# A change to a kernel

A Trainium2 kernel in raw Bass. Each change is traced through the code before it is run; then its result is given, and at the end why.

## The inputs

From the reference program:

~~~python
D_MODEL = 1024
BATCH = 1
SEQ = 128
DEPTH = 1
DEC_BATCH = 1
DEC_SEQ = 256
PAST_LEN = 128
GRID_W = 64
EPS = 1e-6
N_MOD = 6
A_HEADS = 8
A_HEAD_DIM = 64
A_V_DIM = 2 * A_HEAD_DIM
A_QK_W = A_HEADS * 2 * A_HEAD_DIM
A_V_W = A_HEADS * A_V_DIM
Q_BLOCK = 128
ROPE_BASE = 10000.0
S_INNER = 2 * D_MODEL
S_HEADDIM = 64
S_HEADS = S_INNER // S_HEADDIM
S_GROUPS = 4
S_HPG = S_HEADS // S_GROUPS
S_STATE = 128
S_CONV = 3
S_CHUNK = 128
S_CONV_CH = S_INNER + 2 * S_GROUPS * S_STATE
N_EXPERTS = 16
EC_FACTOR = 2
D_FF = 2 * D_MODEL
IN_SIZES = (A_QK_W, A_QK_W, A_V_W, S_INNER, S_CONV_CH, 2 * S_HEADS, 2 * D_MODEL)
IN_SPLIT = tuple(sum(IN_SIZES[:i + 1]) for i in range(len(IN_SIZES) - 1))
IN_WIDTH = sum(IN_SIZES)
kernel_name = 'hybrid_diffattn_ssd_ec_diffusion_step'
~~~

The reference program's inputs, by name, type and shape:

~~~text
x_prompt: float32 [1, 128, 1024]
x_sample: float32 [1, 256, 1024]
cache_k: float32 [1, 1, 128, 8, 128]
cache_v: float32 [1, 1, 128, 8, 128]
state_ssd: float32 [1, 1, 2, 32, 64, 128]
c: float32 [1, 1024]
c_ctx: float32 [1024]
w_ada: float32 [1, 1024, 6144]
b_ada: float32 [1, 6144]
g_pre_mix: float32 [1, 1024]
g_post_mix: float32 [1, 1024]
g_pre_ffn: float32 [1, 1024]
g_post_ffn: float32 [1, 1024]
w_in: float32 [1, 1024, 10304]
lam_q1: float32 [1, 64]
lam_k1: float32 [1, 64]
lam_q2: float32 [1, 64]
lam_k2: float32 [1, 64]
w_subln: float32 [1, 128]
conv_w: float32 [1, 3, 3072]
conv_b: float32 [1, 3072]
dt_bias: float32 [1, 2, 32]
a_log: float32 [1, 2, 32]
d_skip: float32 [1, 32]
w_ssd_norm: float32 [1, 2048]
w_o_attn: float32 [1, 1024, 1024]
w_o_ssd: float32 [1, 2048, 1024]
w_out: float32 [1, 1024, 1024]
w_router: float32 [1, 1024, 16]
w_gate: float32 [1, 16, 1024, 2048]
w_up: float32 [1, 16, 1024, 2048]
w_down: float32 [1, 16, 2048, 1024]
~~~

## The kernel

This version passes the check below. Parts that the changes do not touch are left out, as marked.

~~~python
import math
from contextlib import ExitStack
import numpy as np
import concourse.bass as bass
from concourse import mybir
F32 = mybir.dt.float32
U32 = mybir.dt.uint32
ALU = mybir.AluOpType
ACT = mybir.ActivationFunctionType
AX = mybir.AxisListType
P = 128
NT = 3
NTOK = NT * P
D = 1024
KT = D // P
EPS = 1e-6
CW = 512
A_HEADS, A_HD, A_VD = 8, 64, 128
S_INNER, S_HEADS, S_HD, S_GROUPS, S_STATE = 2048, 32, 64, 4, 128
S_HPG = S_HEADS // S_GROUPS
NE, CAP_P, CAP_S, D_FF = 16, 16, 32, 2048
CAP = CAP_P + CAP_S
HALF = P // 2
GE = 4
# ... lines 25 to 30 left out
FF_SLOTS = 6
C_ID, C_ON, C_TF, C_TB, C_COS, C_SIN, C_IO, C_END = 0, 128, 256, 384, 512, 768, 1024, 1026
HEAD_ORDER = np.arange(P).reshape(2, 2, 2, A_HD // 4).transpose(0, 2, 1, 3).reshape(P)
ADA_ORDER = (0, 2, 1, 3, 4, 5, 6, 7, 8, 9, 10, 11)
V_A, V_B, V_DT, V_AL, V_DS, V_END = 0, 96, 209, 273, 337, 369
def mixer_chunks():
    todo = [(("ada", n), "w_ada", ADA_ORDER[n] * CW, 0, slot) for n, slot in enumerate((0, 1, "a", "b"))]
    ring = [(("x", 4), "w_in", B0, 0), (("x", 5), "w_in", C0, 0)]
    for g in range(S_GROUPS):
# ... lines 40 to 55 stand in the diff
def by_partition(block):
    return block.reshape(KT, P, -1).transpose(1, 0, 2).reshape(P, -1)
def lay_out_small(inputs):
    def col(name):
        return np.asarray(inputs[name], np.float32).reshape(-1, P).T
    def row(name):
# ... lines 62 to 73 left out
def lay_out_weights(inputs):
# ... lines 75 to 80 left out
    gate, up, down = (np.asarray(inputs[n])[0] for n in ("w_gate", "w_up", "w_down"))
# ... lines 82 to 123 left out
        self.eng, self.sem, self.n = eng, sem, 0
# ... lines 125 to 129 left out
def build(nc, t_in, t_out, consts, scratch):
    ctx = ExitStack()
    with ctx:
        arena = ctx.enter_context(nc.sbuf_tensor("arena", [P, 53184], F32))
        psum = ctx.enter_context(nc.psum_tensor("psum", [P, 8, 512], F32))
        sems = {}
        def sem(name):
            if name not in sems:
                sems[name] = ctx.enter_context(nc.semaphore(name))
            return sems[name]
        def at(kib, *shape):
            n = int(np.prod(shape))
            off = int(kib * 256)
            assert off + n <= 53184, (kib, shape)
            v = arena[:, off:off + n]
            if len(shape) == 1:
                return v
            names = "abcd"[:len(shape)]
            return v.rearrange(f"p ({' '.join(names)}) -> p {' '.join(names)}",
                               **{k: s for k, s in zip(names[1:], shape[1:])})
        slots = [at(16 * s, KT, CW) for s in range(FF_SLOTS)]
        slot_pairs = [at(32 * s, 2, KT * CW) for s in range(FF_SLOTS // 2)]
        cst = at(96, C_END)
        ident, tri_f, tri_b = cst[:, C_ID:C_ID + P], cst[:, C_TF:C_TF + P], cst[:, C_TB:C_TB + P]
        ones = cst[:, C_ON:C_ON + P]
# ... lines 155 to 163 left out
        vec_a, vec_b = vecs[:, V_A:V_B], vecs[:, V_B:V_DT]
        dt_bias, a_neg, d_skip = vecs[:, V_DT:V_AL], vecs[:, V_AL:V_DS], vecs[:, V_DS:V_END]
        cond = at(109, KT, 32)
        mod = small(48, 2)
# ... lines 168 to 171 left out
        free_after_ssd = sm[0]
# ... lines 173 to 178 left out
        h1T = at(110, KT, NTOK)
        mergedT = at(122, KT, NTOK)
# ... lines 181 to 205 left out
        gsT = at(192.25, KT, NTOK)
# ... lines 207 to 210 left out
        gaT = at(190, KT, NTOK)
# ... lines 212 to 214 left out
        prob = at(71, 2, 2, NTOK)
        amix = at(77, 2, NTOK)
        aT = at(80, 2, NTOK)
        o_sb = at(83, 4, P)
        o_junk = at(85, P)
        proj_tmp = at(86, 2, NTOK)
        x = at(110, NT, D)
        hT = at(122, 16, HALF)
        xe = at(126, KT, HALF)
        wr, wr_scaled = at(free_after_ssd, KT, NE), at(free_after_ssd + 0.5, 2, KT, NE)
        wr_shift, wr_bias = at(free_after_ssd + 1.5, 2, KT, NE), at(free_after_ssd + 2.5, 2, NE)
        l_bias = at(free_after_ssd + 2.625, 2, NE)
        lg, affin = at(free_after_ssd + 2.75, NT, NE), at(free_after_ssd + 3, NT, NE)
# ... lines 228 to 231 left out
        early_6, early_7a, early_7b = at(178, KT, CW), at(194, 6, CW), at(130, 2, CW)
# ... lines 233 to 242 left out
        sq_out = at(166, D)
        ysq_out = at(162, 2, CW)
# ... lines 245 to 251 stand in the diff
        diag = at(203.75, 2, 4, P)
# ... lines 253 to 259 stand in the diff
        chunk_no = {c[0]: n for n, c in enumerate(MIXER_CHUNKS)}
        chunk_slot = [c[4] for c in MIXER_CHUNKS]
        slot_load = [chunk_slot[:n].count(s_) for n, s_ in enumerate(chunk_slot)]
        last_in_slot = [max([m for m in range(n) if chunk_slot[m] == s_], default=None) for n, s_ in enumerate(chunk_slot)]
        AT = {}
        units = [(g, t) for g in range(S_GROUPS) for t in range(NT)]
        def beside(g, t):
            if g + 1 < S_GROUPS:
                return [[("x", g + 1, 0), ("x", g + 1, 1)], [("x", g + 1, 2), ("x", g + 1, 3), ("z", g + 1, 0)],
                        [("z", g + 1, 1), ("z", g + 1, 2)]][t]
# ... lines 270 to 283 stand in the diff
        beside_experts = {(n // 6, n % 6): p for n, p in enumerate(pieces, 4)}
        n_dispatch = len(beside_experts)
# ... lines 286 to 291 left out
        def place(n):
            if n == 15:
                return "ff_early6", 2, early_6
            s_, count = ((n - 9) % FF_SLOTS, 2) if n < 15 else ((n - 16) % FF_SLOTS, 3)
# ... lines 296 to 306 left out
        def _(pe):
            n_p, n_x, n_f, n_t = [0], [0], [0], [0]
            x_ring = [4, 4, 0]
            AT["chunk_end"] = {}
            def p_written():
                pe.wait_ge(sem("p_free"), n_p[0])
            def x_written():
                pe.wait_ge(sem("x_free"), n_x[0])
            def p_bank(k=1):
                n = n_p[0]
                n_p[0] += k
                if n + k > 4:
                    pe.wait_ge(sem("p_free"), n + k - 4)
                return psum[:, n % 4] if k == 1 else None
            def p_done(mm):
                mm.then_inc(sem("p_ready"), 1)
            def x_bank():
                n = n_x[0]
                n_x[0] += 1
                first, size, since = x_ring
                if n - since >= size:
                    pe.wait_ge(sem("x_free"), n - size + 1)
                return psum[:, first + (n - since) % size]
            def x_ring_is(first, size):
                x_written()
                x_ring[:] = first, size, n_x[0]
            def x_done(mm):
                mm.then_inc(sem("x_ready"), 1)
            def chunk(*key):
                n = chunk_no[key]
                slot = chunk_slot[n]
                pe.wait_ge(sem(f"w_in_slot{slot}"), 16 * (slot_load[n] + 1))
                return weight_slot[slot]
            def chunk_used(key, signal="p_ready", value=None):
                AT["chunk_end"][chunk_no[key]] = (signal, n_p[0] if value is None else value)
            def cm_tile(key, ct, src=None, by_block=False):
                src = h1T if src is None else src
# ... lines 344 to 364 left out
            def ada(n, b):
                w = chunk("ada", n)
                for k in range(KT):
                    q = k % 4
                    mm = pe.matmul(b[32 * q:32 * q + 32, :], cond[:, k, :], w[:, k, :], start=k < 4, stop=k >= 4,
                                   tile_position=(0, 32 * q))
                return mm
            def ada_cm(j):
# ... lines 373 to 382 stand in the diff
                ada_at.append(("p_free", n_p[0]))
            ada_at = []
            AT["ada_x"] = []
# ... lines 386 to 416 left out
            for ts in ((0,), (1, 2)):
                b = p_bank()
                for i, t in enumerate(ts):
                    for k in range(KT):
                        mm = pe.matmul(b[:, i * 64:(i + 1) * 64], h1T[:, k, t * P:(t + 1) * P], dt_w[:, k, :],
                                       start=k == 0, stop=k == KT - 1)
                p_done(mm)
# ... lines 424 to 429 stand in the diff
            for t in range(NT):
                transposes([BC[:, g, TOK[t]:TOK[t] + P] for g in range(4)])
            btm_at = n_x[0]
# ... lines 433 to 487 left out
                        pe.wait_ge(sem("x_free"), btm_at)
# ... lines 489 to 514 left out
                        pe.wait_ge(sem("x_free"), hT1_at)
# ... lines 516 to 524 left out
            pe.wait_ge(sem("x_free"), cm_at[5])
            for j in range(2):
                n0 = n_p[0]
                p_bank(4)
                for k2 in range(2):
# ... lines 530 to 532 left out
                    key = ("o_ssd", 2 * j + k2)
                    w = chunk(*key)
                    for ct in range(4):
# ... lines 536 to 539 left out
                        if k2 == 1:
                            p_done(mm)
                    if k2 == 1:
                        chunk_used(key)
# ... lines 544 to 578 stand in the diff
            assert n_p[0] % 2 == 0
            AT["attn"] = n_p[0]
            pe.wait_ge(sem("p_free"), AT["v"])
# ... lines 582 to 585 left out
            def scores(i):
                h, t = pairs[i]
                k0, kn = (0, P) if t == 0 else (P, NTOK)
# ... lines 589 to 608 left out
            for i in range(NA + 2):
                if i + 1 < NA:
                    if pairs[i + 1][1] == 0:
                        pe.wait_ge(sem("f_free"), ropes[2 * pairs[i + 1][0] + 1])
# ... lines 613 to 622 left out
                if i >= NA:
                    ct = i - NA
# ... lines 625 to 627 left out
                    pe.wait_ge(sem("x_free"), o_at[NA - 4])
                    out_of_attn(ct, range(KT - 1))
                if 1 <= i <= NA:
                    h, t = pairs[i - 1]
                    pe.wait_ge(sem("x_free"), aT_at[i - 1])
# ... lines 633 to 637 left out
                    x_done(mm)
                if 2 <= i <= NA + 1:
# ... lines 640 to 649 stand in the diff
                x_done(pe.matmul(b[:, :], ones, diag[:, n % 2].rearrange("p q r -> p (q r)"), start=True, stop=True))
            AT["oTa"] = n_x[0]
            AT["aT_last"] = aT_at[-1]
            x_ring_is(4, 4)
            for j in range(2):
                for ct in range(4 * j, 4 * j + 4):
                    if ct >= 2:
                        n = n_p[0]
                        p_bank()
# ... lines 659 to 679 left out
                        pe.wait_ge(sem("x_free"), x2_at[t, k // 4])
# ... lines 681 to 684 left out
            def mixer_out(t, j, between={}):
                w_o = chunk("out", j)
                n = 2 * TILES.index(t) + j
                if n >= 4:
                    pe.wait_ge(sem("yg_ready"), n - 3)
# ... lines 690 to 712 left out
            def sample_part(b, q, k):
                for t in (1, 2):
                    mm = pe.matmul(b[:, q * P:(q + 1) * P], x[:, t, k * P:(k + 1) * P], S0_s[:, t - 1, :],
                                   start=t == 1, stop=t == 2)
# ... lines 717 to 726 stand in the diff
            x_to_cm(0, 0)
# ... lines 728 to 734 stand in the diff
            for q in range(2):
                mm = sample_part(first_bank, q, q)
# ... lines 737 to 749 left out
            for half in range(2):
                b = p_bank() if half else x_bank()
                for q in range(4):
# ... lines 753 to 758 stand in the diff
            pe.wait_ge(sem("pads_zero"), 3)
            def piece(kind, n):
                number = piece_no[kind, n]
# ... lines 762 to 792 left out
            def combine(g, half):
# ... lines 794 to 799 left out
                for n, t in enumerate(TILES):
                    bank = combine_banks(g)[half][n]
# ... lines 802 to 807 left out
            def first_expert():
                x_in = xe0[:, :, 0, :]
# ... lines 810 to 815 left out
                for c in range(EC):
# ... lines 817 to 822 left out
                    elif c < 6:
                        pe.wait_ge(sem(f"ff_slot{c}"), 16)
                        w = slots[c]
                    else:
                        name, count, w = place(c)
# ... lines 828 to 834 stand in the diff
                        j, up = (c - 8) // 2, c % 2
                        bank, src, k0 = 5 + j, hT, KT * up
                    opens, closes = c < 8 or not up, c < 8 or up
# ... lines 838 to 851 left out
                    if c < 8:
                        mm.then_inc(sem("gu_ready" if up else "ff_used"), 1)
                        if up and j:
                            h_to_cm(j - 1)
                    else:
                        mm.then_inc(sem(f"d_ready{j}" if up else "ff_used"), 1)
                    if up:
                        piece_after(0, c // 2)
            def unit(m):
                if m >= FIRST_PAIR:
                    p, count = pair_place(m)
                    pe.wait_ge(sem(f"ff_pair{p}"), 16 * count)
                    return slots[2 * p], slots[2 * p + 1]
                for n in (2 * m, 2 * m + 1):
                    name, count, _ = place(n)
                    pe.wait_ge(sem(name), 16 * count)
# ... lines 868 to 975 left out
        def _(sp):
            sp.dma_start(vecs, t_in["vectors"]).then_inc(sem("vec_in"), 16)
            sp.dma_start(x_cm.rearrange("p k n -> p (k n)"), t_in["x_cm"]).then_inc(sem("x_in"), 16)
# ... lines 979 to 987 stand in the diff
                    sp.wait_ge(sem(name), value)
                sp.dma_start(weight_slot[slot].rearrange("p k n -> p (k n)"), mixer_w[n]).then_inc(sem(f"w_in_slot{slot}"), 16)
                if n == chunk_no["x", 4]:
                    sp.dma_start(lam_in.rearrange("p a d -> p (a d)"), t_in["lam"]).then_inc(sem("lam_in"), 16)
                if n == chunk_no["x", 5]:
                    sp.dma_start(dt_w.rearrange("p k n -> p (k n)"), dt_cols).then_inc(sem("dtw_in"), 16)
                    sp.dma_start(cst[:, C_TF:C_END], consts[:, C_TF:C_END]).then_inc(sem("const_rest"), 16)
# ... lines 995 to 997 left out
            def load_early(c, dst, k0, n=None):
                n_ = dst.shape[1]
                n = c if n is None else n
                sp.dma_start(dst.rearrange("p k n -> p (k n)"), expert_w[n // EC, n % EC // 2, :, n % 2, k0 * CW:(k0 + n_) * CW])\
                  .then_inc(sem(f"ff_early{c}"), 16)
            def chunk_used_up(c):
                if c >= 8 and c % 2:
                    sp.wait_ge(sem(f"d_ready{(c - 8) // 2}"), 1)
                elif c % 2:
                    sp.wait_ge(sem("gu_ready"), c // 2 + 1)
                else:
                    sp.wait_ge(sem("ff_used"), c // 2 + 1)
            def unit_used_up(m):
                e, u = divmod(m, 6)
                if e == NE - 1 and u == 2:
                    sp.wait_ge(sem("down_half"), e)
                elif u < 4:
                    sp.wait_ge(sem("up_ready" if u % 2 else "gate_ready"), 2 * e - 1 + u // 2)
                else:
                    sp.wait_ge(sem("down_ready" if u == 5 else "down_half"), e)
            used("o_attn", 0)
            load(0, 0)
            sp.wait_ge(sem("x_ready"), AT["aT_last"])
            load(4, 4)
# ... lines 1022 to 1037 stand in the diff
            load_early(8, early_8b, 4)
            for n in range(9, 15):
# ... lines 1040 to 1049 left out
            for m in range(FIRST_PAIR, 6 * NE):
                p, _ = pair_place(m)
                unit_used_up(m - 3)
                if m < 6 * NE - 3:
                    sp.dma_start(slot_pairs[p], expert_w[m // 6, m % 6]).then_inc(sem(f"ff_pair{p}"), 16)
# ... lines 1055 to 1058 left out
                else:
                    sp.dma_start(slots[2 * p].rearrange("p k n -> p (k n)"), expert_w[m // 6, m % 6, :, 0])\
                      .then_inc(sem(f"ff_pair{p}"), 16)
                    for h in range(2):
                        sp.dma_start(slots[2 * p + 1][:, 4 * h:4 * h + 4].rearrange("p k n -> p (k n)"),
                                     expert_w[m // 6, m % 6, :, 1, 4 * h * CW:4 * (h + 1) * CW])\
                          .then_inc(sem(f"ff_{'last' if m == 6 * NE - 1 else 'mid'}{h}"), 16)
            for n, t in enumerate(TILES[:2]):
                sp.wait_ge(sem("out_ready"), n + 1)
                sp.dma_start(t_out["xs"][0, (t - 1) * P:t * P, :], x[:, t, :]).then_inc(sem("x_stored"), 16)
            for h in range(2):
                sp.wait_ge(sem("out_ready"), NT + h)
                sp.dma_start(t_out["xp"][0][:, h * CW:(h + 1) * CW], x[:, 0, h * CW:(h + 1) * CW]).then_inc(sem("x_stored"), 16)
            sp.wait_ge(sem("x_stored"), 16 * (NT + 1))
# ... lines 1073 to 1086 left out
            pool.wait_ge(sem("x_free"), AT["csT"])
# ... lines 1088 to 1108 left out
                    pool.wait_ge(sem("x_ready"), AT["y"][u - 2])
# ... lines 1110 to 1144 left out
            pool.wait_ge(sem("x_ready"), AT["routed"])
# ... lines 1146 to 1152 left out
        def _(act):
            n_p, n_t, n_c = [0], [0], [0]
            use_of_conv = []
            def p_take():
                n = n_p[0]
                n_p[0] += 1
                act.wait_ge(sem("p_ready"), n + 1)
                return psum[:, n % 4]
            def p_free(ins):
                return ins.then_inc(sem("p_free"), 1)
# ... lines 1163 to 1169 left out
            act.wait_ge(sem("x_in"), 16)
            act.activation(x_sq.rearrange("p k n -> p (k n)"), x_cm.rearrange("p k n -> p (k n)"), ACT.Square)\
               .then_inc(sem("x_sq_ready"), 1)
            def ada(j):
                b = p_take()
                if j >= 2:
                    act.wait_ge(sem("x_ready"), AT["ada_x"][j - 2])
                p_free(act.activation(mod_rows[:, j % 2, :], b[:, :], ACT.Copy))
# ... lines 1178 to 1190 left out
                act.wait_ge(sem("p_free"), n_p[0])
# ... lines 1192 to 1203 left out
                act.wait_ge(sem("p_free"), n)
# ... lines 1205 to 1243 left out
            def distances(u):
                g, t = units[u]
                for d in range(2):
                    n = 2 * u + d
                    act.wait_ge(sem(f"cs_in{n % 4}"), 16 * (n // 4 + 1))
                    for h in range(S_HPG):
                        e_ = ebuf[:, n % 4, h, :]
                        last = act.activation(e_, e_, ACT.Identity, scale=-1.0,
                                              bias=cs[:, t, 32 * d + 8 * g + h:32 * d + 8 * g + h + 1])
                    last.then_inc(sem("d_ready"), 1)
            def decays(u):
# ... lines 1255 to 1257 left out
                act.activation(e_, e_, ACT.Exp, scale=-1.0).then_inc(sem("e_ready"), 1)
                act.wait_ge(sem("x_free"), AT["cb"][u])
                for h in range(S_HPG):
                    last = act.activation(ebuf[:, 2 * (u % 2) + 1, h, :], cbm[:, u % 2, 0, :], ACT.Copy,
                                          scale=dt[:, t, 8 * g + h:8 * g + h + 1])
                last.then_inc(sem("wf_ready"), 1)
# ... lines 1264 to 1276 left out
            for i in range(KT):
                b = p_take()
                if i >= 2:
                    act.wait_ge(sem("merged_ready"), i - 1)
                else:
                    act.wait_ge(sem("ssd_over"), 1)
                p_free(act.activation(proj_tmp[:, i % 2, :], b[:, 0:NTOK], ACT.Copy, scale=0.5))
            n_f, n_rope = [0], [0]
            def filled(kind, n):
                n_f[0] += 1
                act.wait_ge(sem("f_ready"), n_f[0])
                b = psum[:, 4]
                if kind in ("q", "k"):
                    i = n_rope[0]
                    n_rope[0] += 1
                    if i >= 2:
                        act.wait_ge(sem("rope_done"), i - 1)
                    act.activation((qT if kind == "q" else kT)[:, n, 0:P], b[:, 0:P], ACT.Copy)
                    act.activation(rope_raw[:, i % 2, :], b[:, P:NTOK], ACT.Copy).then_inc(sem("f_free"), 1)
                    act.wait_ge(sem("f_free"), n_f[0])
                    for p0 in range(0, P, 32):
                        p1 = p0 ^ 32
# ... lines 1299 to 1310 stand in the diff
                    b = p_take()
                    vb = 0 if t == 0 else t + 1
                    p_free(act.activation(vT[:, vb, j * CW:(j + 1) * CW], b[:, :], ACT.Copy))
# ... lines 1314 to 1325 left out
            for i in range(NA):
                if i + 1 < NA:
# ... lines 1328 to 1335 stand in the diff
                    act.wait_ge(sem("merged_ready"), KT + i - 1)
                p_free(act.activation(proj_tmp[:, i % 2, :], b[:, 0:NTOK], ACT.Copy, scale=0.5))
            def y_square(t, j):
                if t != TILES[0]:
                    act.wait_ge(sem("p_free"), n_p[0] - 1)
# ... lines 1341 to 1352 left out
            act.wait_ge(sem("x_free"), AT["oTa"])
# ... lines 1354 to 1359 left out
            l_exp(1)
# ... lines 1361 to 1368 stand in the diff
                n_ = GE * cap
                for q in range(4):
                    k = 4 * half + q
                    last = act.activation(xe0[:, k, :, o:o + cap], b[:, q * n_:(q + 1) * n_].rearrange("p (e c) -> p e c", c=cap),
# ... lines 1373 to 1379 left out
            def diagonals(n):
# ... lines 1381 to 1383 left out
                for q in range(4):
                    act.activation(diag[:, n % 2, q, :], ident, ACT.Copy,
                                   scale=gpost[:, KT + 4 * j + q, cnd:cnd + 1]).then_inc(sem("diag2_ready"), 1)
            def staged(e, bank, width, c0, qs=(0, 1)):
                i = e % GE
                for q in qs:
                    for dst, lo in ((stage_s, 0), (stage_p, CAP_S)):
                        cp = act.activation(dst[CAP_S * i:CAP_S * (i + 1), c0 + q * width:c0 + (q + 1) * width],
                                            psum[HALF * q + lo:HALF * q + lo + CAP_S, bank, 0:width], ACT.Copy)
                cp.then_inc(sem("stage_written"), 1)
# ... lines 1394 to 1400 stand in the diff
            act.wait_ge(sem("h_done"), 6)
            for e in range(1, NE):
# ... lines 1403 to 1405 left out
                for u in range(2):
# ... lines 1407 to 1409 left out
                    act.activation(sg_wide, psum[:, hidden_banks(e, u)[0], :], ACT.Silu).then_inc(sem("sg_wide_ready"), 1)
# ... lines 1411 to 1426 left out
        def _(dve):
            c = Count(dve, sem("dve_step"))
            n_x, n_t, n_c = [0], [0], [0]
            x_ring = [4, 4, 0]
            z_at = {}
            def x_take():
                n = n_x[0]
                n_x[0] += 1
                dve.wait_ge(sem("x_ready"), n + 1)
                first, size, since = x_ring
                return psum[:, first + (n - since) % size]
            def x_free(ins):
                return ins.then_inc(sem("x_free"), 1)
# ... lines 1440 to 1442 left out
            def x_settle():
                dve.wait_ge(sem("x_free"), n_x[0])
            def wide(v, n):
                return v.unsqueeze(2).broadcast_to([v.shape[0], v.shape[1], n])
# ... lines 1447 to 1465 left out
            for t in range(NT):
                dve.tensor_scalar(rdiag[:, t, :], ident, stat[:, t:t + 1], None, ALU.mult).then_inc(sem("rdiag_ready"), 1)
# ... lines 1468 to 1471 left out
            def ada_cm(s):
                j = ADA_ORDER[s]
                m4 = mod[:, 4 * j:4 * j + 4, :]
                b = x_take()
                parts = b[:, :].rearrange("p (a q r) -> p a r q", a=4, q=4)[:, :, 0:2, :]
# ... lines 1477 to 1482 stand in the diff
                return dve.tensor_copy(dst[:, KT + lo:KT + lo + n, :], mod[:, sh + lo:sh + lo + n, :])
            for half in range(2):
                ada_cm(2 * half)
# ... lines 1486 to 1499 left out
            dve.wait_ge(sem("x_ready"), n_x[0])
            for col in (0, P + 1, PAD + 1):
                last = dve.memset(raw2[:, :, col:col + 1], 0.0)
            last.then_inc(sem("pads_ready"), 1)
# ... lines 1504 to 1520 left out
            def items(todo):
                prev = None
                for it in [*todo, None]:
                    nxt = None
                    if it and it[0] == "x":
# ... lines 1526 to 1528 left out
                        nxt = (conv_out, i, BC[:, 4 * (it[1] - 4) + it[2], :] if it[1] >= 4 else xs[:, it[2], :])
                    elif it and it[0] == "z":
                        nxt = (z_out, it[1], it[2])
# ... lines 1532 to 1537 stand in the diff
            link(dve.tensor_tensor(dt, dt, bias3, ALU.add))
            link(dve.tensor_scalar(cs, dt, -1.0, None, ALU.mult))
# ... lines 1540 to 1551 left out
            link(dve.scalar_tensor_tensor(dt, dt, 0.0, e_cs, ALU.max, ALU.add))
            dve.wait_ge(sem("a_exp"), 1)
# ... lines 1554 to 1559 stand in the diff
            b = x_take()
            x_free(dve.tensor_copy(cs, b[:, 0:NT * 64].rearrange("p (t h) -> p t h", h=64)))
            b = x_take()
# ... lines 1563 to 1567 left out
            dve.wait_ge(sem("x_ready"), n_x[0])
# ... lines 1569 to 1679 left out
            dve.wait_ge(sem("stored"), 32 * S_GROUPS)
            dve.wait_ge(sem("p_free"), AT["gs"])
# ... lines 1682 to 1690 stand in the diff
                i = n_rope[0]
                n_rope[0] += 1
                dst = qT[:, h, P:NTOK] if kind == "q" else kT[:, h, 2 * P:4 * P]
# ... lines 1694 to 1708 left out
            def mix(j):
                n = keys(j)
                dve.wait_ge(sem("p_free"), AT["scores"][j] + 2)
# ... lines 1712 to 1719 left out
            for i in range(NA + 2):
# ... lines 1721 to 1728 left out
                if 1 <= i <= NA:
# ... lines 1730 to 1735 left out
                    dve.tensor_tensor_reduce(out=o_junk, in0=o_sb[:, j % 4, :], in1=o_sb[:, j % 4, :],
                                             scale=1.0 / A_VD, scalar=EPS, op0=ALU.mult, op1=ALU.add,
                                             accum_out=stat[:, 16 + j % 4:17 + j % 4]).then_inc(sem("oms_ready"), 1)
                if 2 <= i <= NA + 1:
# ... lines 1740 to 1747 stand in the diff
                    pw[0] += 1
                    dve.tensor_scalar(o_sb[:, j % 4, :], o_sb[:, j % 4, :], stat[:, 12 + j % 4:13 + j % 4], None, ALU.mult)\
# ... lines 1750 to 1766 left out
            def merge(i):
                dve.wait_ge(sem("p_free"), AT["attn_end"] + i + 1)
                tv = proj_tmp[:, i % 2, :]
                link(dve.scalar_tensor_tensor(tv, gaT[:, i, :], 1.0, tv, ALU.add, ALU.mult))
                dve.tensor_tensor(mergedT[:, i, :], mergedT[:, i, :], tv, ALU.add).then_inc(sem("merged_ready"), 1)
# ... lines 1772 to 1791 left out
                dve.wait_ge(sem("p_free"), at_)
                cols_ = slice(j * CW, (j + 1) * CW)
                dve.tensor_tensor(y[:, t, cols_], psum[:, (at_ - 1) % 4], Gb[:, min(t, 1), cols_], ALU.mult)\
                   .then_inc(sem("yg_ready"), 1)
            def y_mean(t):
                m = TILES.index(t)
                dve.wait_ge(sem("p_free"), AT["w_out"][2 * m + 1])
# ... lines 1799 to 1803 left out
                dve.wait_ge(sem("yg_ready"), 2 * m + 2)
# ... lines 1805 to 1871 left out
            x_turned(0, 0)
# ... lines 1873 to 1879 stand in the diff
            x_settle()
# ... lines 1881 to 1890 left out
            for k in range(4):
                last = dve.tensor_scalar(xe0[:, k, :, CAP_S:CAP], b[:, k * HALF:(k + 1) * HALF].rearrange("p (e c) -> p e c", c=CAP_P),
# ... lines 1893 to 1903 left out
            def piece(kind, n):
# ... lines 1905 to 1920 left out
                elif kind == "turn" and n < 2:
                    last = dve.tensor_copy(Gt_s[:, 2 * n:2 * n + 2, :].rearrange("p j t -> p (j t)"), b[:, :])
                elif kind == "turn":
                    last = dve.tensor_copy(Gt_p.rearrange("p j t -> p (j t)"), b[:, :])
                elif kind == "xe_s":
                    last = dve.tensor_scalar(xeT[:, n, :, 0:CAP_S], b[:, 0:(NE - GE) * CAP_S].rearrange("p (e c) -> p e c", c=CAP_S),
                                             aff2[:, n, 1:2], aff2[:, KT + n, 1:2], ALU.mult, ALU.add)
                elif kind == "xe_p":
                    m_ = (NE - GE) * CAP_P
                    for q in range(2):
                        k = 2 * n + q
                        last = dve.tensor_scalar(xeT[:, k, :, CAP_S:CAP], b[:, q * m_:(q + 1) * m_].rearrange("p (e c) -> p e c", c=CAP_P),
                                                 aff2[:, k, 0:1], aff2[:, KT + k, 0:1], ALU.mult, ALU.add)
                else:
                    last = dve.tensor_copy(Gb[:, n // 2, (n % 2) * CW:(n % 2 + 1) * CW], b[:, :])
                last.then_inc(sem("piece_free"), 1)
# ... lines 1937 to 1939 left out
            def combined(g, half):
                for n, t in enumerate(TILES):
                    dve.wait_ge(sem("comb_ready"), 6 * g + 3 * half + n + 1)
                    acc = y[:, t, half * CW:(half + 1) * CW]
                    bank = psum[:, combine_banks(g)[half][n], :]
                    if g == 0:
                        dve.tensor_copy(acc, bank).then_inc(sem("comb_done"), 1)
                    else:
                        dve.tensor_tensor(acc, acc, bank, ALU.add).then_inc(sem("comb_done"), 1)
            def first_hidden_to_cm(j):
                dve.wait_ge(sem("hT_psum"), j + 1)
                dve.tensor_copy(hT[:, 4 * j:4 * j + 4, :].rearrange("p (q a) s -> p a q s", a=2),
# ... lines 1952 to 1958 stand in the diff
                piece_after(0, j)
# ... lines 1960 to 2049 left out
~~~

## The check

Each version is built for the chip and then run in the instruction-level simulator with its race detector on. The run must end, and the outputs must be finite and agree with the reference within bounds. A version can fail by a data race, a semaphore race, a deadlock, NaN or inf, wrong values, a read of memory that it has not written, or a refusal by the build. The simulator fills memory that was never written with NaN and refuses most reads of bytes that still belong to an earlier tile.

## Change 1, to the kernel above

~~~diff
--- before.py
+++ after.py
@@ -40,16 +40,16 @@
         ring += [(("x", g), "w_in", X0 + g * CW, 0), (("z", g), "w_in", Z0 + g * CW, 0)]
     ring += [(("g", j), "w_in", GS0 + j * CW, 0) for j in range(2)]
     ring += [(("o_ssd", 2 * j + k), "w_o_ssd", j * CW, k) for j in range(2) for k in range(2)]
-    todo += [(*c, n % 2) for n, c in enumerate(ring)]
+    ring = [(*c, n % 2) for n, c in enumerate(ring)]
     def w_in(kind, j, slot):
         return (kind, j), "w_in", {"q": Q0, "k": K0, "v": V0, "ga": GA0}[kind] + j * CW, 0, slot
-    def ada(n, slot=3):
+    def ada(n, slot):
         return ("ada", n), "w_ada", ADA_ORDER[n] * CW, 0, slot
-    todo += [w_in("v", 0, 2), w_in("v", 1, 3), w_in("q", 0, 0), w_in("k", 0, 1), w_in("ga", 0, 2), ada(4), ada(5)]
-    todo += [w_in("q", 1, 0), ada(6), w_in("k", 1, 1), ada(7), w_in("ga", 1, 2), ada(8), ada(9)]
-    todo += [(("o_attn", 0), "w_o_attn", 0, 0, 0), ada(10)]
+    todo += [*ring[:2], ada(4, "d"), ada(5, "e"), *ring[2:-1]]
+    todo += [ada(6, 2), ada(7, 3), ada(8, "b"), ada(9, "f"), ada(10, "a"), ada(11, "g"), ring[-1]]
+    todo += [w_in("v", 0, 2), w_in("v", 1, 3), w_in("q", 0, 0), w_in("k", 0, 1), w_in("ga", 0, 2)]
+    todo += [w_in("q", 1, 0), w_in("k", 1, 1), w_in("ga", 1, 2), (("o_attn", 0), "w_o_attn", 0, 0, 0)]
     todo += [(("out", 0), "w_out", 0, 0, 2), (("o_attn", 1), "w_o_attn", CW, 0, 3), (("out", 1), "w_out", CW, 0, 1)]
-    todo += [ada(11, "c")]
     return todo
 MIXER_CHUNKS = mixer_chunks()
 EC = 12
@@ -245,7 +245,6 @@
         h_sb = at(156, 2, 2 * P)
         sg = at(158, 2, 2 * P)
         h_wide, sg_wide = at(156, CW), at(158, CW)
-        late_row = at(160, CW)
         Gb = at(170, 2, D)
         xeT = at(178, KT, NE - GE, CAP)
         Gt_p, Gt_s = at(196, 4, P), at(198, 4, 2 * P)
@@ -253,7 +252,8 @@
         yg = at(178, NT, D)
         mod_rows = at(89.25, 2, CW)
         weight_slot = {0: slots[0], 1: slots[1], 2: slots[2], 3: slots[3], "a": slots[4], "b": at(134, KT, CW),
-                       "c": early_6}
+                       "d": at(156, KT, CW), "e": at(73, KT, CW), "f": at(176.25, KT, CW), "g": slots[5]}
+        ada_part = at(205.5, CW)
         last_sq = at(32, 2, NT, CW)
         mixer_w, expert_w, dt_cols = t_in["mixer_chunks"], t_in["expert_chunks"], t_in["dt_columns"]
         NM = len(MIXER_CHUNKS)
@@ -270,14 +270,14 @@
             return [[("g", i) for i in range(3)], [("g", i) for i in range(3, 6)], [("g", 6), ("g", 7)]][t]
         pairs = [(h, t) for h in range(A_HEADS) for t in range(NT)]
         NA = len(pairs)
-        middle, ending = {}, {}
+        middle = {}
         for h in range(A_HEADS - 1):
             middle[3 * h], middle[3 * h + 1], middle[3 * h + 2] = ("q", h + 1), ("k", h + 1), ("ga", h)
-            if 1 <= h <= 5:
-                ending[3 * h] = ("ada", 3 + h)
-        middle[NA - 3], middle[NA - 2], middle[NA - 1] = ("ada", 9), ("ga", 7), ("ada", 10)
-        def modulations(i):
-            return [work[i][1] for work in (middle, ending) if i in work and work[i][0] == "ada"]
+        middle[NA - 2] = ("ga", 7)
+        def ada_sums(n):
+            return weight_slot[chunk_slot[chunk_no["ada", n]]][:, 0:2, :]
+        def ada_rows(n):
+            return weight_slot[chunk_slot[chunk_no["ada", n]]][:, 2, :]
         TILES = (1, 2, 0)
         pieces = [("index", "s"), ("index", "p"), ("turn", 0), ("turn", 1), ("turn", 2)]
         pieces += [("xe_s", k) for k in range(KT)] + [("xe_p", n) for n in range(KT // 2)]
@@ -373,10 +373,26 @@
                 pe.wait_ge(sem(ada_at[j][0]), ada_at[j][1])
                 b = x_bank()
                 for ct in range(4):
-                    row = late_row if j == 11 else mod_rows[:, j % 2]
-                    mm = pe.transpose(b[:, ct * P:(ct + 1) * P], row[:, ct * P:(ct + 1) * P], ident)
+                    mm = pe.transpose(b[:, ct * P:(ct + 1) * P], mod_rows[:, j % 2, ct * P:(ct + 1) * P], ident)
                 x_done(mm)
                 AT["ada_x"].append(n_x[0])
+            def ada_summed(n):
+                pe.wait_ge(sem("ada_step"), 16 * (n - 2))
+                b = x_bank()
+                for q in range(4):
+                    mm = pe.matmul(b[32 * q:32 * q + 32, :], ones[:, 0:32], ada_sums(n + q // 2)[:, q % 2, :],
+                                   start=True, stop=True, tile_position=(0, 32 * q))
+                x_done(mm)
+                summed_at[n] = n_x[0]
+            def ada_turned(n):
+                pe.wait_ge(sem("x_free"), summed_at[n])
+                b = x_bank()
+                for ct in range(4):
+                    mm = pe.transpose(b[:, ct * P:(ct + 1) * P], ada_rows(n)[:, ct * P:(ct + 1) * P], ident)
+                x_done(mm)
+                for m in (n, n + 1):
+                    chunk_used(("ada", m), "x_ready", n_x[0])
+            summed_at = {}
             def first_ada(n):
                 p_done(ada(n, p_bank()))
                 chunk_used(("ada", n))
@@ -424,6 +440,9 @@
             AT["dt"] = n_p[0]
             for ct in range(4):
                 cm_tile(("x", 0), ct)
+                if ct == 1:
+                    ada_summed(4)
+            ada_turned(4)
             x_items = {0: n_t[0] + 4}
             n_t[0] += 7
             pe.wait_ge(sem("t_used"), after_bc)
@@ -544,35 +563,39 @@
                     else:
                         mm.then_inc(sem("half_used"), 1)
                         chunk_used(key, "half_used", j + 1)
+                    if j and k2 == 0:
+                        ada_summed(6)
+            ada_turned(6)
+            ada_summed(8)
             fills = []
             def fill(kind, n):
                 if n_f[0]:
                     pe.wait_ge(sem("f_free"), n_f[0])
                 n_f[0] += 1
                 b = psum[:, 4]
-                if kind == "ada":
-                    ada(n, b).then_inc(sem("f_ready"), 1)
-                    chunk_used((kind, n), "f_ready", n_f[0])
-                    ada_at.append(("f_free", n_f[0]))
-                else:
-                    key = (kind, n // 4)
-                    w = chunk(*key)
-                    for k in range(KT):
-                        mm = pe.matmul(b[:, 0:NTOK], w[:, k, n % 4 * P:(n % 4 + 1) * P], h1T[:, k, :],
-                                       start=k == 0, stop=k == KT - 1)
-                    mm.then_inc(sem("f_ready"), 1)
-                    if n % 4 == 3:
-                        chunk_used(key, "f_ready", n_f[0])
+                key = (kind, n // 4)
+                w = chunk(*key)
+                for k in range(KT):
+                    mm = pe.matmul(b[:, 0:NTOK], w[:, k, n % 4 * P:(n % 4 + 1) * P], h1T[:, k, :],
+                                   start=k == 0, stop=k == KT - 1)
+                mm.then_inc(sem("f_ready"), 1)
+                if n % 4 == 3:
+                    chunk_used(key, "f_ready", n_f[0])
                 if kind in ("q", "k"):
                     ropes.append(n_f[0])
                     AT["qk_last"] = n_f[0]
             ropes = []
-            x_ring_is(5, 3)
             AT["v0"] = n_p[0]
             for t in range(NT):
                 tm_tile(("v", 0), t)
+                if t == 0:
+                    ada_turned(8)
+            ada_summed(10)
             for t in range(NT):
                 tm_tile(("v", 1), t)
+                if t == 0:
+                    ada_turned(10)
+                    x_ring_is(5, 3)
                 if t < 2:
                     fill(("q", "k")[t], 0)
             AT["v"] = n_p[0]
@@ -640,10 +663,6 @@
                     pe.wait_ge(sem("on_ready"), i - 1)
                     transposes([o_sb[:, (i - 2) % 4, :]])
                     o_at.append(n_x[0])
-                for n in modulations(i - 1):
-                    ada_cm(n)
-                if i in ending:
-                    fill(*ending[i])
             def spread(n):
                 pe.wait_ge(sem("diag_ready"), 4 * (n + 1))
                 b = x_bank()
@@ -717,10 +736,6 @@
                 return mm
             mixer_out(0, 0, {2: turn_sample, 6: lambda: router(2)})
             mixer_out(0, 1, {2: sample_affinity})
-            pe.wait_ge(sem("yg_ready"), 3)
-            p_done(ada(11, p_bank()))
-            chunk_used(("ada", 11))
-            ada_at.append(("p_free", n_p[0]))
             pe.wait_ge(sem("idx_ready"), 1)
             b = x_bank()
             x_done(pe.matmul(b[:, 0:GE * CAP_S], ones[0:NE, :], idx0_s[0:NE, :], start=True, stop=True))
@@ -728,7 +743,6 @@
             x_to_cm(0, 1)
             router(0)
             AT["routed"] = n_x[0]
-            ada_cm(11)
             pe.wait_ge(sem("yg_ready"), 6)
             pe.wait_ge(sem("S0_ready"), 2)
             first_bank = p_bank()
@@ -753,6 +767,7 @@
                     k = 4 * half + q
                     mm = pe.matmul(b[:, q * HALF:(q + 1) * HALF], x[:, 0, k * P:(k + 1) * P], S0_p, start=True, stop=True)
                 (p_done if half else x_done)(mm)
+            assert (n_p[0] - 1) % 4 == 0
             pe.wait_ge(sem("p_free"), n_p[0] - 1)
             first_half_at = n_x[0]
             pe.wait_ge(sem("x_free"), first_half_at)
@@ -828,7 +843,7 @@
                         pe.wait_ge(sem(name), 16 * count)
                     if c < 8:
                         j, up = c // 2, c % 2
-                        bank, src, k0 = 2 * up + j % 2, x_in, 0
+                        bank, src, k0 = 2 * up + 1 - j % 2, x_in, 0
                         if not up:
                             pe.wait_ge(sem("h_done"), j + 1)
                     else:
@@ -979,9 +994,11 @@
             def used(*key):
                 name, value = AT["chunk_end"][chunk_no[key]]
                 sp.wait_ge(sem(name), value)
-            for n in range(NM - 1):
+            for n in range(NM):
                 slot, m = chunk_slot[n], last_in_slot[n]
-                if slot in (2, 3) and m is None:
+                if n == chunk_no["ada", 5]:
+                    used("ada", 2)
+                if n == chunk_no["ada", 6]:
                     sp.wait_ge(sem("ssd_over"), 1)
                 if m is not None:
                     name, value = AT["chunk_end"][m]
@@ -1022,16 +1039,14 @@
             used("o_attn", 1)
             load(3, 3)
             sp.wait_ge(sem("attn_over"), 1)
-            sp.dma_start(early_6.rearrange("p k n -> p (k n)"), mixer_w[NM - 1]).then_inc(sem("w_in_slotc"), 16)
             load(5, 5)
+            load_early(6, early_6, 0)
             load_early(7, early_7a, 0)
             used("out", 0)
             load(2, 2)
             used("out", 1)
             load(1, 1)
             load_early(7, early_7b, 6)
-            used("ada", 11)
-            load_early(6, early_6, 0)
             sp.wait_ge(sem("yg_ready"), 6)
             load_early(8, early_8a, 0)
             sp.wait_ge(sem("x_free"), AT["routed"])
@@ -1299,12 +1314,7 @@
                         last = act.activation(rope_partner[p0:p0 + 32, i % 2, :], rope_raw[p1:p1 + 32, i % 2, :], ACT.Copy)
                     last.then_inc(sem("partner_ready"), 1)
                     return
-                elif kind == "ga":
-                    last = act.activation(gaT[:, n, :], b[:, 0:NTOK], ACT.Tanh, scale=0.5)
-                else:
-                    act.wait_ge(sem("x_ready"), AT["ada_x"][n - 2])
-                    last = act.activation(mod_rows[:, n % 2, :], b[:, :], ACT.Copy)
-                last.then_inc(sem("f_free"), 1)
+                act.activation(gaT[:, n, :], b[:, 0:NTOK], ACT.Tanh, scale=0.5).then_inc(sem("f_free"), 1)
             act.wait_ge(sem("merged_ready"), KT)
             for j in range(2):
                 for t in range(NT):
@@ -1328,8 +1338,6 @@
                     exps(i + 1)
                 if i in middle:
                     filled(*middle[i])
-                if i in ending:
-                    filled(*ending[i])
             for i in range(KT):
                 b = p_take()
                 if i >= 2:
@@ -1361,8 +1369,6 @@
             l_exp(2)
             y_square(0, 0)
             y_square(0, 1)
-            b = p_take()
-            p_free(act.activation(late_row, b[:, :], ACT.Copy))
             x_square(0)
             def to_experts(half, cnd, o, cap):
                 b = p_take()
@@ -1394,7 +1400,7 @@
             for j in range(4):
                 act.wait_ge(sem("gu_ready"), j + 1)
                 act.wait_ge(sem("h_done"), j + 1)
-                act.activation(sg[:, j % 2, :], psum[:, j % 2, 0:2 * P], ACT.Silu).then_inc(sem("sg_ready"), 1)
+                act.activation(sg[:, j % 2, :], psum[:, 1 - j % 2, 0:2 * P], ACT.Silu).then_inc(sem("sg_ready"), 1)
             for j in range(2):
                 act.wait_ge(sem(f"d_ready{j}"), 1)
                 staged(0, 5 + j, 2 * P, j * CW)
@@ -1477,6 +1483,37 @@
                 x_free(dve.tensor_reduce(m4, parts, AX.X, ALU.add))
                 x_settle()
                 link(dve.tensor_tensor(m4, m4, wide(vec_a[:, 4 * j:4 * j + 4], 2), ALU.add))
+            ada_ops = [(n, k, c_) for n in range(4, 12) for k in range(KT) for c_ in (1, 0)]
+            ada_done = [0]
+            def ada_steps(count):
+                for i in range(ada_done[0], ada_done[0] + count):
+                    n, k, c_ = ada_ops[i]
+                    slot = chunk_slot[chunk_no["ada", n]]
+                    w, by = weight_slot[slot], cond[:, k, c_:c_ + 1]
+                    if (k, c_) == (0, 1):
+                        dve.wait_ge(sem(f"w_in_slot{slot}"), 16 * (slot_load[chunk_no["ada", n]] + 1))
+                    if k == 0:
+                        if i:
+                            dve.wait_ge(sem("ada_step"), i)
+                        dve.tensor_scalar(w[:, 0, :] if c_ == 0 else ada_part, w[:, 0, :], by, None, ALU.mult)\
+                           .then_inc(sem("ada_step"), 1)
+                    else:
+                        so_far = w[:, 0, :] if c_ == 0 else ada_part
+                        dve.wait_ge(sem("ada_step"), i - 1)
+                        dve.scalar_tensor_tensor(w[:, 1, :] if (k, c_) == (KT - 1, 1) else so_far, w[:, k, :], by, so_far,
+                                                 ALU.mult, ALU.add).then_inc(sem("ada_step"), 1)
+                ada_done[0] += count
+            def ada_row(n):
+                b = x_take()
+                x_free(dve.tensor_copy(ada_rows(n), b[:, :]))
+            def ada_out(n):
+                b = x_take()
+                parts = b[:, :].rearrange("p (a q r) -> p a q r", a=4, q=4)
+                for m in (n, n + 1):
+                    j, q = ADA_ORDER[m], 2 * (m - n)
+                    last = dve.tensor_tensor(mod[:, 4 * j:4 * j + 4, :], parts[:, :, q:q + 2, 0],
+                                             wide(vec_a[:, 4 * j:4 * j + 4], 2), ALU.add)
+                x_free(last)
             def affine(dst, sc, sh, gain, lo=0, n=KT):
                 dve.scalar_tensor_tensor(dst[:, lo:lo + n, :], mod[:, sc + lo:sc + lo + n, :], 1.0,
                                          wide(vec_a[:, gain + lo:gain + lo + n], 2), ALU.add, ALU.mult)
@@ -1532,6 +1569,10 @@
                     if prev:
                         prev[0](*prev[1:])
                     prev = nxt
+                    if it and it[0] == "x" and it[1] >= 4:
+                        ada_steps(4)
+                    if it == ("x", 0, 2):
+                        ada_row(4)
             items([("x", 4 + j, c_) for j in range(2) for c_ in range(4)])
             dve.wait_ge(sem("p_free"), AT["dt"])
             bias3 = dt_bias.unsqueeze(1).broadcast_to([P, NT, 64])
@@ -1554,6 +1595,7 @@
             link(dve.tensor_scalar(a_neg, a_neg, -1.0, None, ALU.mult))
             dve.tensor_tensor(tmp_a, dt, a_neg.unsqueeze(1).broadcast_to([P, NT, 64]), ALU.mult).then_inc(sem("da_ready"), 1)
             items([("x", 0, c_) for c_ in range(4)])
+            ada_out(4)
             for t in range(NT):
                 b = x_take()
                 x_free(dve.tensor_copy(BTM[:, t, :], b[:, :]))
@@ -1682,9 +1724,22 @@
             x_settle()
             dve.memset(lam_t[:, 6:7], 0.0).then_inc(sem("ssd_over"), 1)
             for i in range(KT):
+                if i == 4:
+                    ada_steps(18)
+                    ada_row(6)
+                    ada_steps(4)
                 dve.wait_ge(sem("p_free"), AT["gs"] + i + 1)
                 dve.scalar_tensor_tensor(mergedT[:, i, :], gsT[:, i, :], 1.0, proj_tmp[:, i % 2, :],
                                          ALU.add, ALU.mult).then_inc(sem("merged_ready"), 1)
+                ada_steps((7, 7, 7, 11, 7, 7, 6, 0)[i])
+            ada_out(6)
+            ada_steps(6)
+            ada_row(8)
+            ada_steps(6)
+            ada_out(8)
+            ada_steps(10)
+            ada_row(10)
+            ada_out(10)
             x_ring[:] = 5, 3, n_x[0]
             n_rope = [0]
             def rope(kind, h):
@@ -1740,8 +1795,6 @@
                     h, t = divmod(i - 2, NT)
                     b = x_take()
                     x_free(dve.tensor_scalar(oTa[:, h, t * P:(t + 1) * P], b[:, 0:P], vec_b[:, 112:113], None, ALU.mult))
-                for n in modulations(i - 1):
-                    ada_cm(n)
                 if 1 <= i <= NA:
                     j = i - 1
                     dve.wait_ge(sem("pow_done"), pw[0] + 1)
@@ -1873,7 +1926,6 @@
             x_turned(0, 1)
             x_mean(0)
             logits(0)
-            ada_cm(11)
             affinity(0)
             b = x_take()
             x_free(dve.tensor_copy(affT[0:NE, 0:P], b[0:NE, 0:P]))
@@ -1952,7 +2004,7 @@
                                 psum[:, 4, 0:2 * P].rearrange("p (a q s) -> p a q s", a=2, q=2)).then_inc(sem("hT_done"), 1)
             for j in range(4):
                 dve.wait_ge(sem("sg_ready"), j + 1)
-                dve.tensor_tensor(h_sb[:, j % 2, :], sg[:, j % 2, :], psum[:, 2 + j % 2, 0:2 * P], ALU.mult)\
+                dve.tensor_tensor(h_sb[:, j % 2, :], sg[:, j % 2, :], psum[:, 3 - j % 2, 0:2 * P], ALU.mult)\
                    .then_inc(sem("h_done"), 1)
                 if j:
                     first_hidden_to_cm(j - 1)
~~~

### Trace

1. Hunks in order.
 - Chunk list: the ada chunks 4 to 11 move before v/q/k/ga, into slots d, e, 2, 3, b, f, a, g.
 - `late_row` goes. New `weight_slot` entries are d at 156 KiB, e at 73, f at 176.25 and g = `slots[5]`; new `ada_part` at 205.5.
 - `ending` and `modulations` go; `ada_sums` and `ada_rows` come.
 - PE gains `ada_summed` and `ada_turned`, called beside x0, o_ssd and v. `fill` loses its ada branch and `x_ring_is(5, 3)` moves.
 - `ada(11)` near the output is gone on PE, ACT and DVE. An assert is added on `n_p`.
 - The first expert's gate/up banks are swapped.
 - SP: the loop runs to NM, with waits at ada 5 and ada 6; the early_6 load moves.
 - DVE gains `ada_steps`, `ada_row` and `ada_out`.

2. Do the DVE steps count out? `ada_ops` has 8 × 8 × 2 = 128 entries. The x4/x5 items run 8 × 4 = 32. The merge loop adds 7+7+7+11 = 32, giving 64. At i = 4 it adds 18 and 4, giving 86, then 7, 7, 6 give 106. The tail adds 6, 6, 10, giving 112, 118, 128. PE waits `16 * (n - 2)`: 32, 64, 96, 128. Each target is reached before DVE's matching `ada_row`, at 32, 82, 112 and 128. The counts agree.

3. Are the accumulation dependencies covered? Step i with k > 0 waits for `ada_step` >= i - 1, so step i - 2, which wrote `so_far`, is complete. At k = 0 it waits for i, which covers the in-place overwrite of `w[:, 0, :]` just read by the c_ = 1 step, and reuse of `ada_part`. At (7, 1) the output is `w[:, 1, :]`, last read at k = 1. The waits hold.

4. Is the arithmetic the same? The ones matmul sums partitions of `ada_sums(n + q // 2)[:, q % 2, :]` into rows 32q to 32q+31. The operands are [128, 32] and [128, 512], the output is one bank, and each column tile writes its own quadrant. After the transpose, column 32q + r carries q, and `parts[:, :, q:q + 2, 0]` with q = 0 or 2 selects the two conditions of one chunk. Index 0 holds cond column 0 and index 1 column 1. Shapes [P, 4, 2] match `mod`, and only one input of the add is in PSUM. `ada_turned` waits for `summed_at[n]`, so the row copy has landed.

5. Could PE and DVE block each other? During o_ssd j = 1, `ada_summed(6)` needs 64 steps, reached after merge i = 3. Merges 0 to 3 need only the j = 0 tiles. DVE's 18 steps at i = 4 need chunks 8 and 9, whose loads come before `ring[-1]` and wait only for `ssd_over` and old ends. `ada_turned(8)` follows one v tile, while DVE's `ada_row(8)` waits for no v result. No cycle appears. Whether cm_tile uses x banks lies in left-out lines, so the order of takes around x0 is not fully visible.

6. Banks of the first expert. The gate is in 1 - j%2 and up in 3 - j%2; ACT reads `1 - j % 2` and DVE `3 - j % 2`. The removed `p_bank` and the removed `p_take` go together. With `(n_p - 1) % 4 == 0` the unfreed bank is 0, and j = 0 uses 1 and 3. This is consistent if the assert holds.

7. Space of the new buffers, in bytes per partition. `ada_part` starts at float 52608 and ends at 53120, under 53184. It overlaps `diag` (203.75 to 207.75), which is used much later. e spans 73 to 89 and shares 73 to 80 with slot a (64 to 80); `used("ada", 2)` precedes the load. f spans 176.25 to 192.25 and ends where `gsT` begins. The SSD-time tenants of d and e are left out.

8. Slot g spans 80 to 96 KiB. What else lives there while it is loaded? `proj_tmp = at(86, 2, NTOK)` holds 768 floats, 3 KiB, 86 to 89. That is inside g: the end of w[:, 3] (86 to 88) and the first half of w[:, 4] (88 to 90). `mod_rows` at 89.25 is also inside, but its readers belong to the early ada chunks.

9. When is g written? At ada 6 SP does `sp.wait_ge(sem("ssd_over"), 1)`. Chunks 7 to 11 follow; slot g has `m is None`, so ada 11 gets no wait of its own, and slots b and a wait only for ada 3 and ada 2, long finished. The load is therefore issued shortly after `ssd_over`.

10. When is `proj_tmp` used? After the same `ssd_over`, ACT runs `act.activation(proj_tmp[:, i % 2, :], b[:, 0:NTOK], ACT.Copy, scale=0.5)` for i = 0 to 7, and DVE reads `proj_tmp[:, i % 2, :]` into `mergedT[:, i, :]`. For i = 0 ACT waits on `p_ready` and `ssd_over` only; for i = 2 on `merged_ready` 1. Neither ACT nor DVE waits on `w_in_slotg` before these accesses; DVE waits on it only at step 112, after all eight merges. SP waits on no `merged_ready`. So the DMA write of 86 to 89 and, for i = 0 to 3, ACT's writes, as well as DVE's reads, have no order.

11. Could timing make it harmless? If the DMA lands last, it overwrites a `proj_tmp` tile between ACT and DVE. If ACT writes last, weight rows 3 and 4 of ada 11 hold projection values and the modulation is wrong. Neither is protected by a semaphore. PE order does not help: the j = 0 tiles (i = 0 to 3) do not depend on o_ssd 3.

12. Could `proj_tmp` be rebound in left-out lines? The printed binding is the only one visible, and both printed users take this name. The verdict rests on it.

13. Weighing: the step counts, algebra and bank swap close. The unordered overlap of slot g with `proj_tmp` exists on every schedule, and a race detector meets it during the SSD merge, before any output is compared. Wrong values would be the later consequence. The forecast is a data race between the ada 11 load and ACT's or DVE's `proj_tmp` accesses.

Verdict before the run: it fails with a data race (chance of passing: 12 in 100).

### Result

The version failed with a data race.

~~~text
RaceCondition: Single-core race (core 0)
WRITE(arena) without proper synchronization with prior op WRITE(arena) that updates w_in_slotg to 16, but this WRITE only waited on w_in_slotg >= 0. The prior op is SDMA packets on HWDGE queue of SP (qSPDynamicHW) engines 0,1,2,3,4,5,6,7,8,9,10,11,12,13,14,15 (#31 on engine 0).
Prior Instruction I-4370 :  SP DMACopy out=[dt.float32@arena_set+20480:[[53184, 128], [1, 4096]]] in=[dt.float32@in_mixer_chunks_set+13631488:[[4096, 128], [1, 4096]]] queue=qSPDynamicHW mode=Copy oob_is_err=True cce_op=AluOpType.bypass single_packet=False ant_dge_precooked=True  update:S[w_in_slotg]+=16
Current Instruction I-5571 : ACT Activation wait:S[ssd_over]>=1 out=[dt.float32@arena_set+22016:[[53184, 128], [1, 384]]] in=[dt.float32@psum_set+1024:[[4096, 128], [1, 384]], 0, 0.5, 0] func=ActivationFunctionType.Copy  update:S[p_free]++1
~~~

## Trying a fix

Steps 8 to 10 found it. I-4370 is the ada 11 load at float 20480, slot g; I-5571 is ACT's proj_tmp write at float 22016, which waits only for ssd_over. The load must wait for all KT merges, hence follow ring[-1], which feeds them.

~~~diff
--- before.py
+++ after.py
@@ -47,5 +47,5 @@
         return ("ada", n), "w_ada", ADA_ORDER[n] * CW, 0, slot
     todo += [*ring[:2], ada(4, "d"), ada(5, "e"), *ring[2:-1]]
-    todo += [ada(6, 2), ada(7, 3), ada(8, "b"), ada(9, "f"), ada(10, "a"), ada(11, "g"), ring[-1]]
+    todo += [ada(6, 2), ada(7, 3), ada(8, "b"), ada(9, "f"), ada(10, "a"), ring[-1], ada(11, "g")]
     todo += [w_in("v", 0, 2), w_in("v", 1, 3), w_in("q", 0, 0), w_in("k", 0, 1), w_in("ga", 0, 2)]
     todo += [w_in("q", 1, 0), w_in("k", 1, 1), w_in("ga", 1, 2), (("o_attn", 0), "w_o_attn", 0, 0, 0)]
@@ -999,4 +999,6 @@
                 if n == chunk_no["ada", 5]:
                     used("ada", 2)
+                if n == chunk_no["ada", 11]:
+                    sp.wait_ge(sem("merged_ready"), KT)
                 if n == chunk_no["ada", 6]:
                     sp.wait_ge(sem("ssd_over"), 1)
~~~

The eighth merged_ready follows every ACT write and DVE read of proj_tmp in the SSD merge. DVE has done 106 steps then and needs ada 11 only from step 112, and ring[-1] is already issued, so no cycle appears. Later proj_tmp writes follow ada_step 128 through PE. The main risk is a second overlap of slots a, b, f or g with a left-out tenant such as vT, which the first race may have hidden. Chance of passing: 76 in 100.

The patched version failed with a data race.

~~~text
PsumBankConflict: PSUM bank conflict (core 0): PE WRITE(psum) and the earlier Activation READ(psum) both use PSUM bank 4, partitions 0-31, and nothing orders them: the earlier instruction is Activation instruction #626 and engine PE is only synchronized with Activation instructions through #625. Two engines may not access one 2048-byte PSUM bank within the same 32-partition quadrant at the same time, reads included and whether or not their bytes overlap (here partitions 0-127 on Activation and 0-127 on PE): the bank is one single-ported RAM per partition and the hardware does not arbitrate. On trn2 the NEFF runs to completion and NRT reports TRAINIUM_NC_ERROR_TYPE_PSUM_COLLISION (NRT_EXEC_COMPLETED_WITH_ERR, code 1004), a colliding read can return corrupted data and a colliding Activation or DVE write is mostly dropped; measured for every pairing of a PE write, an Activation read or write and a DVE read or write in one block, clean across quadrants and across banks. Order the two with a semaphore wait, or put them on different banks. (neuron-cc's scheduler fences such pairs, in a pas
~~~

### A second try, on top of the first

The slotg message is gone; another fault that the first race hid now shows. PE writes bank 4 while only synchronized with Activation through #625; the earlier read is #626. The message is cut before it names PE's line. ACT reads bank 4 in filled. With the removed ada 10 fill, the last is ("ga", 7) at i = NA - 2, right after exps(NA - 1), likely #625. Its read raises f_free, but no further fill waits for it. Before the change, ada_cm(10) waited for the f_free of the last fill; the change removed it with modulations. x_ring_is(4, 4) waits for x_free alone, and makes bank 4 the next x bank. The repair must supply f_free at n_f[0] there, once, before any x bank can be bank 4.

~~~diff
--- before.py
+++ after.py
@@ -670,4 +670,5 @@
             AT["oTa"] = n_x[0]
             AT["aT_last"] = aT_at[-1]
+            pe.wait_ge(sem("f_free"), n_f[0])
             x_ring_is(4, 4)
             for j in range(2):
~~~

The wait covers the last ACT read of bank 4, ga 7, before the ring returns to it. ACT reaches that read from fills and scores that PE has already issued, so no deadlock should follow, and no later f_free increment is printed. The remaining risk is another order that only the removed ada_cm or ada(11) calls supplied, such as around the first expert's bank 0 or in left-out lines. Chance of passing: 77 in 100.

The patched version passed the check.

The pass confirms both waits together; the patched version was not run on a chip. The patch cures both faults. Ada 11 has to wait for all eight merges in slot g, and the v, q, k and ga loads queued behind it on SP now wait for them too. PE's line in the second message is not printed: that it is the first write of bank 4 after `x_ring_is(4, 4)` is read from the code, and the pass with only the `f_free` wait added bears it out. "waits only for ssd_over" is loose for I-5571's place in the code: `p_take` also waits on `p_ready`, as step 10 says.

## Why change 1 failed

The deciding rule comes from the message and from the Trainium skill's page "DMA: Bandwidth & Descriptors": only the full completion count shows that data has landed. Two engines released by one semaphore have no order between them. Before the change `slots[5]` was first filled by `load(5, 5)`, after `attn_over`, so the same ACT lines were safe.

The second rule is in the Trainium skill's page "PSUM — Partial Sum Buffer": two engines may not access one bank in the same quadrant at once, reads included, so the accesses of two engines to it must be ordered, also where the bank passes from one use to another.

A chip is exposed to the first fault too (not run): the DMA could replace projections before DVE reads them, or ACT could leave projections in rows 3 and 4 of the weights.

The trace in hindsight. The forecast was right. Steps 8 to 10 decided it, and the pair reported is the DMA write against ACT's write.

Step 8 is false in "the end of w[:, 3] (86 to 88)". A row is 512 floats, 2 KiB, so 86 to 88 KiB is all of `w[:, 3]`. The finding is unaffected. The trace also did not ask what orders bank 4 between the last `fill` and `x_ring_is(4, 4)` once the ada fills are gone, and the fault of the second run lay there.

The step counts 32, 64, 86, 106, 112, 118, 128 recount correctly, and they let the ada 11 load wait for the merges without a cycle. Step 12's doubt, whether `proj_tmp` is rebound, is settled by the address 22016. Steps 5 and 7 left the x0 order and the earlier tenants of slots d and e to unseen lines; the patched version's pass shows that no fault was detected there.

To carry over. When a weight load is moved earlier into a slot, list every named buffer inside its byte range that is still used after the load may start. Check that a completion wait separates them, since two engines released by the same semaphore are not ordered with each other. When a call is removed, look for the waits that it made and for later code that relied on them.
